# A change to a kernel

A Trainium2 kernel in Tile for eight cores. Each change is traced through the code before it is run; then its result is given, and at the end why.

## The inputs

From the reference program:

~~~python
D_MODEL = 1024
BATCH = 1
SEQ = 512
DEPTH = 2
N_MIXERS = 2
N_A_LAYERS = (DEPTH + 1) // 2
N_B_LAYERS = DEPTH // 2
CONV_KERNEL = 31
POOL_WINDOWS = (2, 4, 8, 16)
N_POOL_GROUPS = len(POOL_WINDOWS)
POOL_GROUP_DIM = D_MODEL // N_POOL_GROUPS
D_FF = ((8 * D_MODEL // 3 + 127) // 128) * 128
FFN_CONV_KERNEL = 3
RMS_EPS = 1e-6
LN_EPS = 1e-5
kernel_name = "hybrid_conformerconv_msnpool_convffn"
_drawn_inputs = setup_float32
def setup_float32(seed: int = 0) -> dict:
    key = jax.random.key(0)
    ks = jax.random.split(key, 24)
    f32 = jnp.float32
    D, G, Cg = D_MODEL, N_POOL_GROUPS, POOL_GROUP_DIM
    nrm = lambda k, shape, sc: jax.random.normal(k, shape, f32) * sc
    gain = lambda k, shape: 1.0 + 0.05 * jax.random.normal(k, shape, f32)
    return {
        "x": jax.random.normal(ks[0], (BATCH, SEQ, D), f32),
        "norm_mix": gain(ks[1], (DEPTH, D)),
        "norm_ffn": gain(ks[2], (DEPTH, D)),
        "conv_w_pw1": nrm(ks[3], (N_A_LAYERS, D, 2 * D), D ** -0.5),
        "conv_b_pw1": nrm(ks[4], (N_A_LAYERS, 2 * D), 0.02),
        "conv_w_dw": nrm(ks[5], (N_A_LAYERS, CONV_KERNEL, D), CONV_KERNEL ** -0.5),
        "conv_b_dw": nrm(ks[6], (N_A_LAYERS, D), 0.02),
        "conv_ln_g": gain(ks[7], (N_A_LAYERS, D)),
        "conv_ln_b": nrm(ks[8], (N_A_LAYERS, D), 0.02),
        "conv_w_pw2": nrm(ks[9], (N_A_LAYERS, D, D), D ** -0.5),
        "conv_b_pw2": nrm(ks[10], (N_A_LAYERS, D), 0.02),
        "pool_w": nrm(ks[11], (N_B_LAYERS, G, Cg, Cg), Cg ** -0.5),
        "pool_b": nrm(ks[12], (N_B_LAYERS, D), 0.02),
        "pool_scale": gain(ks[13], (N_B_LAYERS, D)),
        "ffn_w_up": nrm(ks[14], (DEPTH, D, 2 * D_FF), D ** -0.5),
        "ffn_w_dw": nrm(ks[15], (DEPTH, FFN_CONV_KERNEL, D_FF), FFN_CONV_KERNEL ** -0.5),
        "ffn_b_dw": nrm(ks[16], (DEPTH, D_FF), 0.02),
        "ffn_w_down": nrm(ks[17], (DEPTH, D_FF, D), D_FF ** -0.5),
        "final_norm": gain(ks[18], (D,)),
    }
def setup_float32(seed=0):
    import zlib
    import numpy as np
    out = dict(_drawn_inputs(seed))
    spreads = {}
    factors = {'conv_b_pw1': 4.253,
     'conv_ln_b': 5.035,
     'conv_b_pw2': 3.193,
     'pool_b': 4.289,
     'ffn_b_dw': 4.644}
    for name, (base, spread) in spreads.items():
        noise = np.random.default_rng([zlib.crc32(name.encode()), seed]).standard_normal(out[name].shape)
        drawn = base * np.exp(spread * noise) if base else spread * noise
        out[name] = __import__('jax').numpy.asarray(drawn.astype(out[name].dtype))
    for name, factor in factors.items():
        out[name] = (out[name] * factor).astype(out[name].dtype)
    return out
def setup_inputs():
    return {k: jnp.asarray(v).astype(jnp.bfloat16) for k, v in setup_float32(0).items()}
~~~

## The kernel

This version passes the check below.

~~~python
from concourse import mybir
import concourse.bass as bass
BF = mybir.dt.bfloat16
F32 = mybir.dt.float32
I32 = mybir.dt.int32
ALU = mybir.AluOpType
ACT = mybir.ActivationFunctionType
NCH = 2
D = 1024
S = 512
P = 128
KT = 8
FFC = 352
MT = [(0, 128), (128, 128), (256, 96)]
TW = S // NCH
TS = TW // 8
HALO = 16
RMS_EPS = 1e-6
LN_EPS = 1e-5
WINS = (2, 4, 8, 16)
ALL = ("core_a", "core_b", "hbm")
def input_shard_spec():
    return {
        "conv_w_dw": (None, None, ALL),
        "conv_b_dw": (None, ALL),
        "ffn_w_dw": (None, None, ALL),
        "ffn_b_dw": (None, ALL),
        "ffn_w_down": (None, ALL, None),
    }
def kernel(tc, ins, outs):
    nc = tc.nc
    out = outs[0]
    x = ins["x"]
    pid = nc.partition_id()
    with (
        tc.sbuf_pool(name="w", bufs=1) as wp,
        tc.sbuf_pool(name="a", bufs=1) as ap_,
        tc.sbuf_pool(name="t", bufs=2) as tp,
        tc.psum_pool(name="pu", bufs=4) as pu,
        tc.psum_pool(name="pd", bufs=2) as pd,
        tc.psum_pool(name="pt", bufs=2) as pt,
    ):
        xo = wp.tile([NCH * TS, D], BF, name="xo")
        for c in range(NCH):
            nc.sync.dma_start(out=xo[c * TS:(c + 1) * TS, :], in_=x[0, bass.ds(pid * TS + c * TW, TS), :])
        pa = wp.tile([P, P], BF, name="pa")
        nc.vector.memset(pa[:], 0.0)
        nc.scalar.dma_start(out=pa[0:16, :], in_=ins["norm_mix"].rearrange("l (k p) -> (l k) p", p=P))
        nc.scalar.dma_start(out=pa[16:47, :], in_=ins["conv_w_dw"][0])
        nc.gpsimd.dma_start(out=pa[47:48, :], in_=ins["conv_b_dw"][0:1, :])
        nc.gpsimd.dma_start(out=pa[48:49, :], in_=ins["conv_b_pw1"][0:1, bass.ds(pid * P, P)])
        nc.gpsimd.dma_start(out=pa[49:50, :], in_=ins["conv_b_pw1"][0:1, bass.ds(pid * P + D, P)])
        w1 = wp.tile([P, KT, 2, P], BF, name="w1")
        for h in range(2):
            nc.sync.dma_start(
                out=w1[:, :, h, :],
                in_=ins["conv_w_pw1"][0, :, bass.ds(pid * P + h * D, P)].rearrange("(k p) e -> p k e", p=P))
        pb = wp.tile([P, P], BF, name="pb")
        nc.vector.memset(pb[:], 0.0)
        r8 = lambda n: ins[n].rearrange("l (k p) -> (l k) p", p=P)
        for i, n in enumerate(["conv_ln_g", "conv_ln_b", "conv_b_pw2", "pool_b", "pool_scale"]):
            nc.scalar.dma_start(out=pb[8 * i:8 * i + 8, :], in_=r8(n))
        nc.scalar.dma_start(out=pb[40:56, :], in_=r8("norm_ffn"))
        nc.scalar.dma_start(out=pb[56:64, :], in_=ins["final_norm"].rearrange("(k p) -> k p", p=P))
        fw = ins["ffn_w_dw"]
        fb = ins["ffn_b_dw"]
        for m, (m0, mw) in enumerate(MT):
            nc.scalar.dma_start(out=pb[64 + 8 * m:70 + 8 * m, 0:mw], in_=fw[:, :, m0:m0 + mw].rearrange("l t f -> (l t) f"))
            nc.scalar.dma_start(out=pb[70 + 8 * m:72 + 8 * m, 0:mw], in_=fb[:, m0:m0 + mw])
        w2 = wp.tile([P, KT, D], BF, name="w2")
        nc.sync.dma_start(out=w2[:], in_=ins["conv_w_pw2"][0].rearrange("(k p) e -> p k e", p=P))
        wup, wdn = [], []
        for l in range(2):
            wu = wp.tile([P, KT, 2, FFC], BF, name=f"wup{l}")
            wd = wp.tile([P, 3, D], BF, name=f"wdn{l}")
            wup.append(wu)
            wdn.append(wd)
        def load_ffn(l):
            for h in range(2):
                nc.sync.dma_start(
                    out=wup[l][:, :, h, :],
                    in_=ins["ffn_w_up"][l, :, bass.ds(pid * FFC + h * 2816, FFC)].rearrange("(k p) f -> p k f", p=P))
            for m, (m0, mw) in enumerate(MT):
                nc.sync.dma_start(out=wdn[l][0:mw, m, :], in_=ins["ffn_w_down"][l, m0:m0 + mw, :])
        load_ffn(0)
        pw = wp.tile([P, 4, 2, 256], BF, name="pw")
        nc.sync.dma_start(out=pw[:], in_=ins["pool_w"][0].rearrange("g (k p) e -> p g k e", p=P))
        load_ffn(1)
        ident = wp.tile([P, P], BF, name="ident")
        nc.gpsimd.memset(ident[:], 1.0)
        nc.gpsimd.affine_select(out=ident[:], in_=ident[:], compare_op=ALU.is_equal, fill=0.0, base=0,
                                pattern=[[-1, P]], channel_multiplier=1)
        ones = wp.tile([P, P], BF, name="ones")
        nc.vector.memset(ones[:], 1.0 / D)
        ict = wp.tile([P, 4, 2 * TS], F32, name="ict")
        for g, w in enumerate(WINS):
            nc.vector.memset(ict[:, g, :], 1.0 / w)
            for t in range(w - 1):
                nc.vector.memset(ict[:, g, t:t + 1], 1.0 / (t + 1))
        def params(src, name):
            ps = pt.tile([P, P], BF, name="pst")
            nc.tensor.transpose(ps[:], src[:], ident[:])
            o = wp.tile([P, P], F32, name=name)
            nc.vector.tensor_copy(o[:], ps[:])
            return o
        prA = params(pa, "prA")
        gmix = [prA[:, 0:8], prA[:, 8:16]]
        wdw = prA[:, 16:47]
        bdw = prA[:, 47:48]
        b1h = wp.tile([P, 2], F32, name="b1h")
        nc.vector.tensor_scalar(b1h[:], prA[:, 48:50], 0.5, None, ALU.mult)
        def bc(col, w):
            return col.unsqueeze(2).to_broadcast([P, KT, w])
        def bk(row, w, k=KT):
            return row.unsqueeze(1).to_broadcast([P, k, w])
        def meansq(sq, w):
            ps = pt.tile([P, w], F32, name="pst")
            for k in range(KT):
                nc.tensor.matmul(ps[:], ones[:], sq[:, k, :], start=(k == 0), stop=(k == KT - 1))
            return ps
        def rnorm(xt, gcol, w, odt, name):
            sq = tp.tile([P, KT, w], BF, name="sq")
            nc.scalar.activation(sq[:], xt, ACT.Square)
            ps = meansq(sq, w)
            xg = tp.tile([P, KT, w], F32, name="xg")
            nc.vector.tensor_tensor(xg[:], xt, bc(gcol, w), ALU.mult)
            r = rsqrt(ps, RMS_EPS, w)
            h = tp.tile([P, KT, w], odt, name=name)
            nc.vector.tensor_tensor(h[:], xg[:], bk(r[:], w), ALU.mult)
            return h
        def rsqrt(ps, eps, w):
            v = tp.tile([P, w], F32, name="rv")
            nc.vector.tensor_scalar(v[:], ps[:], eps, None, ALU.add)
            y = tp.tile([P, w], F32, name="ry")
            yi = y[:].bitcast(I32)
            nc.vector.tensor_scalar(yi, v[:].bitcast(I32), 1, None, ALU.logical_shift_right)
            nc.vector.tensor_scalar(yi, yi, -1.0, float(0x5F3759DF), ALU.mult, ALU.add)
            a = tp.tile([P, w], F32, name="ra")
            for _ in range(2):
                nc.vector.tensor_tensor(a[:], y[:], y[:], ALU.mult)
                nc.vector.scalar_tensor_tensor(a[:], a[:], -0.5, v[:], ALU.mult, ALU.mult)
                nc.vector.scalar_tensor_tensor(y[:], a[:], 1.5, y[:], ALU.add, ALU.mult)
            return y
        H0 = [ap_.tile([P, 8, KT, TS], BF, name=f"H0_{c}") for c in range(NCH)]
        U = [ap_.tile([P, 8, TS], BF, name=f"U_{c}") for c in range(NCH)]
        H1 = [[ap_.tile([P, 8, KT, TS], BF, name=f"H1_{l}_{c}") for c in range(NCH)] for l in range(2)]
        NPC = 2
        MPP = KT // NPC
        WD = [TS + HALO, TS]
        RCV = [[[ap_.tile([P, 8, MPP, WD[l]], BF, name=f"rcv{l}_{c}_{q}") for q in range(NPC)]
                for c in range(NCH)] for l in range(2)]
        Y = [ap_.tile([P, 8, 256], BF, name=f"Y_{c}") for c in range(NCH)]
        allb = [t[:] for t in H0 + U + H1[0] + H1[1] + Y] + [t[:] for l in RCV for c in l for t in c]
        nsem = NCH * (1 + 1 + 2 + 2 * NPC + 1)
        with tc.collective(replica_groups=[list(range(8))], shared_outs=allb, sems=nsem) as cc:
            sems = list(cc.sems)
            def send(dst, src, **kw):
                s = sems.pop()
                inc = cc.remote_dma_broadcast_einops(dst, src, remote_sem=s, **kw)
                cc.wait_inc(s, inc, acquire=[dst])
            AG = "R p (k t) -> S p R (k t)"
            def allgather(dst, h):
                send(dst[:].rearrange("p r k t -> p r (k t)"), h[:].rearrange("p k t -> p (k t)"),
                     repeat="R p f -> S p R f")
            xT = ap_.tile([P, KT, NCH * TS], F32, name="xT")
            ps = pt.tile([P, KT, NCH * TS], BF, name="pst")
            for k in range(KT):
                nc.tensor.transpose(ps[:, k, :], xo[:, k * P:(k + 1) * P], ident[0:NCH * TS, 0:NCH * TS])
            nc.vector.tensor_copy(xT[:], ps[:])
            for c in range(NCH):
                h = rnorm(xT[:, :, c * TS:(c + 1) * TS], gmix[0], TS, BF, "h")
                allgather(H0[c], h)
            prB = params(pb, "prB")
            lng, lnb, b2, plb, pls = [prB[:, 8 * i:8 * i + 8] for i in range(5)]
            gffn = [prB[:, 40:48], prB[:, 48:56]]
            gfin = prB[:, 56:64]
            fdw = [[[prB[:, 64 + 8 * m + 3 * l + t:65 + 8 * m + 3 * l + t] for t in range(3)] for m in range(3)] for l in range(2)]
            fdb = [[prB[:, 70 + 8 * m + l:71 + 8 * m + l] for m in range(3)] for l in range(2)]
            diag = wp.tile([P, 31, P], BF, name="diag")
            for k in range(31):
                nc.vector.tensor_scalar(diag[:, k, :], ident[:], wdw[:, k:k + 1], None, ALU.mult)
            sb = wp.tile([P, KT], F32, name="sb")
            nc.vector.tensor_tensor(sb[:], plb, pls, ALU.mult)
            xb = ap_.tile([P, KT, NCH * TS], F32, name="xb")
            nc.vector.tensor_tensor(xb[:], xT[:], bc(b2, NCH * TS), ALU.add)
            ub = ap_.tile([P, 30 + S], BF, name="ub")
            nc.vector.memset(ub[:, 0:30], 0.0)
            def conv_a(c):
                pa_ = pu.tile([P, TW], F32, name="up")
                pg = pu.tile([P, TW], F32, name="up")
                for h, pp in enumerate((pa_, pg)):
                    for k in range(KT):
                        nc.tensor.matmul(pp[:], w1[:, k, h, :], H0[c][:, :, k, :], start=(k == 0), stop=(k == KT - 1))
                ah = tp.tile([P, TW], F32, name="ah")
                nc.scalar.activation(ah[:], pa_[:], ACT.Identity, bias=b1h[:, 0:1], scale=0.5)
                th = tp.tile([P, TW], F32, name="th")
                nc.scalar.activation(th[:], pg[:], ACT.Tanh, bias=b1h[:, 1:2], scale=0.5)
                nc.vector.scalar_tensor_tensor(ub[:, 30 + c * TW:30 + (c + 1) * TW], th[:], 1.0, ah[:], ALU.add, ALU.mult)
                pc = pd.tile([P, TW], F32, name="dn")
                for k in range(31):
                    nc.tensor.matmul(pc[:], diag[:, k, :], ub[:, c * TW + k:c * TW + k + TW], start=(k == 0), stop=(k == 30))
                v = tp.tile([P, TW], BF, name="v")
                nc.scalar.activation(v[:], pc[:], ACT.Identity, bias=bdw)
                send(U[c][:], v[:].rearrange("p (s t) -> p s t", s=8), rearrange="R p S t -> S p R t")
            x1 = [ap_.tile([P, KT, TS + HALO], F32, name=f"x1_{c}") for c in range(NCH)]
            def conv_b(c):
                u = U[c]
                mean = meansq(u, TS)
                dl = tp.tile([P, KT, TS], F32, name="dl")
                nc.vector.tensor_tensor(dl[:], u[:], bk(mean[:], TS), ALU.subtract)
                sq = tp.tile([P, KT, TS], BF, name="sq")
                nc.scalar.activation(sq[:], dl[:], ACT.Square)
                ps = meansq(sq, TS)
                nc.vector.tensor_tensor(dl[:], dl[:], bc(lng, TS), ALU.mult)
                r = rsqrt(ps, LN_EPS, TS)
                nc.vector.tensor_tensor(dl[:], dl[:], bk(r[:], TS), ALU.mult)
                nc.vector.tensor_tensor(dl[:], dl[:], bc(lnb, TS), ALU.add)
                vv = tp.tile([P, KT, TS], BF, name="vv")
                nc.scalar.activation(vv[:], dl[:], ACT.Silu)
                po = pt.tile([P, KT, TS], F32, name="pst")
                for m in range(KT):
                    for k in range(KT):
                        nc.tensor.matmul(po[:, m, :], w2[:, k, m * P:(m + 1) * P], vv[:, k, :], start=(k == 0), stop=(k == KT - 1))
                nc.vector.memset(x1[c][:, :, 0:HALO], 0.0)
                nc.vector.tensor_tensor(x1[c][:, :, HALO:], po[:], xb[:, :, c * TS:(c + 1) * TS], ALU.add)
                h = rnorm(x1[c][:, :, HALO:], gffn[0], TS, BF, "h")
                allgather(H1[0][c], h)
            acts = [ap_.tile([P, 3, 2 + S], BF, name=f"act{l}") for l in range(2)]
            for l in range(2):
                nc.vector.memset(acts[l][:, :, 0:2], 0.0)
            snds = {}
            def ffn(l, c, xres):
                H = H1[l][c]
                act = acts[l]
                hid = tp.tile([P, 3, TW], BF, name="hid")
                o = 2 + c * TW
                for m, (m0, mw) in enumerate(MT):
                    pA = pu.tile([P, TW], F32, name="up")
                    pG = pu.tile([P, TW], F32, name="up")
                    for h, pp in enumerate((pA, pG)):
                        for k in range(KT):
                            nc.tensor.matmul(pp[0:mw, :], wup[l][:, k, h, m0:m0 + mw], H[:, :, k, :],
                                             start=(k == 0), stop=(k == KT - 1))
                    nc.scalar.activation(act[0:mw, m, o:o + TW], pA[0:mw, :], ACT.Identity)
                    t0 = tp.tile([P, TW], F32, name="t0")
                    nc.vector.tensor_scalar(t0[0:mw, :], act[0:mw, m, o:o + TW], fdw[l][m][2][0:mw], fdb[l][m][0:mw], ALU.mult, ALU.add)
                    nc.vector.scalar_tensor_tensor(t0[0:mw, :], act[0:mw, m, o - 1:o - 1 + TW], fdw[l][m][1][0:mw], t0[0:mw, :], ALU.mult, ALU.add)
                    nc.vector.scalar_tensor_tensor(t0[0:mw, :], act[0:mw, m, o - 2:o - 2 + TW], fdw[l][m][0][0:mw], t0[0:mw, :], ALU.mult, ALU.add)
                    sg = tp.tile([P, TW], F32, name="sg")
                    nc.scalar.activation(sg[0:mw, :], t0[0:mw, :], ACT.Silu)
                    nc.vector.tensor_tensor(hid[0:mw, m, :], pG[0:mw, :], sg[0:mw, :], ALU.mult)
                W = WD[l]
                hl = W - TS
                snd = tp.tile([P, 9, KT, W], BF, name=f"snd{l}")
                snds[l, c] = snd
                if hl:
                    if c == 0:
                        nc.vector.memset(snd[:, 0, :, 0:hl], 0.0)
                    else:
                        nc.vector.tensor_copy(snd[:, 0, :, 0:hl], snds[l, c - 1][:, 8, :, 0:hl])
                mp = 512 // TW
                for q in range(NPC):
                    for mm in range(q * MPP, (q + 1) * MPP, mp):
                        pq = pd.tile([P, mp, TW], F32, name="dn")
                        for j in range(mp):
                            for k, (m0, mw) in enumerate(MT):
                                nc.tensor.matmul(pq[:, j, :], wdn[l][0:mw, k, (mm + j) * P:(mm + j + 1) * P], hid[0:mw, k, :],
                                                 start=(k == 0), stop=(k == 2))
                        src = pq[:].rearrange("p m (s t) -> p s m t", s=8)
                        nc.scalar.copy(snd[:, 0:8, mm:mm + mp, hl:], src)
                        if hl:
                            nc.vector.tensor_copy(snd[:, 1:9, mm:mm + mp, 0:hl], src[:, :, :, TS - hl:])
                    if hl:
                        tgt = snd[:, bass.ds(pid + 1, 1), q * MPP:(q + 1) * MPP, 0:hl].squeeze(1)
                        nc.vector.tensor_tensor(tgt, tgt, xres[:, q * MPP:(q + 1) * MPP, TS:TS + hl], ALU.add)
                    send(RCV[l][c][q][:], snd[:, 0:8, q * MPP:(q + 1) * MPP, :], rearrange="R p S m w -> S p R m w")
            def reduce(l, c, xres, name):
                W = WD[l]
                xo_ = tp.tile([P, KT, W], F32, name=name)
                for q in range(NPC):
                    ps = pt.tile([P, MPP, W], F32, name="pst")
                    for r in range(8):
                        nc.tensor.matmul(ps[:], ident[:], RCV[l][c][q][:, r, :, :], start=(r == 0), stop=(r == 7))
                    nc.vector.tensor_tensor(xo_[:, q * MPP:(q + 1) * MPP, :], ps[:], xres[:, q * MPP:(q + 1) * MPP, :], ALU.add)
                return xo_
            x3 = [ap_.tile([P, KT, TS], F32, name=f"x3_{c}") for c in range(NCH)]
            ic = ap_.tile([P, 4, TS], F32, name="ic")
            nc.vector.tensor_scalar(ic[:], ict[:, :, bass.ds((pid + 7) // 8 * TS, TS)], 1.0, None, ALU.mult)
            def pool_mix(c):
                W = TS + HALO
                x2 = reduce(0, c, x1[c][:], "x2")
                h = rnorm(x2[:], gmix[1], W, F32, "hp")
                xs = tp.tile([P, KT, TS], F32, name="xs")
                nc.vector.tensor_tensor(xs[:], x2[:, :, HALO:], bc(sb[:], TS), ALU.add)
                Sm = tp.tile([P, KT, TS], F32, name="Sm")
                cur = h
                for i, sh in enumerate((1, 2, 4, 8)):
                    k0 = 2 * i
                    nc.vector.tensor_tensor(Sm[:, k0:k0 + 2, :], cur[:, k0:k0 + 2, HALO:], cur[:, k0:k0 + 2, HALO - sh:W - sh], ALU.add)
                    if i < 3:
                        nx = tp.tile([P, KT, W], F32, name=f"win{i}")
                        lo = 2 * sh - 1
                        nc.vector.tensor_tensor(nx[:, k0 + 2:, lo:], cur[:, k0 + 2:, lo:], cur[:, k0 + 2:, lo - sh:W - sh], ALU.add)
                        cur = nx
                pin = tp.tile([P, KT, TS], BF, name="pin")
                if c == 0:
                    for g in range(4):
                        nc.vector.tensor_tensor(Sm[:, 2 * g:2 * g + 2, :], Sm[:, 2 * g:2 * g + 2, :], bk(ic[:, g, :], TS, 2), ALU.mult)
                    nc.vector.tensor_tensor(pin[:], Sm[:], h[:, :, HALO:], ALU.subtract)
                else:
                    for g, w in enumerate(WINS):
                        nc.vector.scalar_tensor_tensor(pin[:, 2 * g:2 * g + 2, :], Sm[:, 2 * g:2 * g + 2, :], 1.0 / w,
                                                       h[:, 2 * g:2 * g + 2, HALO:], ALU.mult, ALU.subtract)
                po = pt.tile([P, KT, TS], F32, name="pst")
                for m in range(KT):
                    for k in range(2):
                        nc.tensor.matmul(po[:, m, :], pw[:, m // 2, k, (m % 2) * P:(m % 2 + 1) * P], pin[:, m // 2 * 2 + k, :],
                                         start=(k == 0), stop=(k == 1))
                nc.vector.tensor_tensor(x3[c][:], po[:], bc(pls, TS), ALU.mult)
                nc.vector.tensor_tensor(x3[c][:], x3[c][:], xs[:], ALU.add)
                hh = rnorm(x3[c][:], gffn[1], TS, BF, "h")
                allgather(H1[1][c], hh)
            def final(c):
                x4 = reduce(1, c, x3[c][:], "x4")
                y = rnorm(x4[:], gfin, TS, BF, "h")
                ps = pt.tile([P, 2, P], BF, name="pst")
                for k in range(KT):
                    q = k // 2
                    nc.tensor.transpose(ps[q * TS:(q + 1) * TS, k % 2, :], y[:, k, :], ident[:])
                yt = tp.tile([P, 256], BF, name="yt")
                nc.vector.tensor_copy(yt[:], ps[:].rearrange("t k p -> t (k p)"))
                send(Y[c][:], yt[:], repeat="R t d -> S t R d")
                for q in range(4):
                    nc.sync.dma_start(
                        out=out[0, c * TW:(c + 1) * TW, q * 256:(q + 1) * 256].rearrange("(r t) d -> t r d", r=8),
                        in_=Y[c][q * TS:(q + 1) * TS, :, :])
            for c in range(NCH):
                conv_a(c)
            for c in range(NCH):
                conv_b(c)
            ffn(0, 0, x1[0])
            for c in range(1, NCH):
                pool_mix(c - 1)
                ffn(0, c, x1[c])
            ffn(1, 0, None)
            pool_mix(NCH - 1)
            for c in range(1, NCH):
                final(c - 1)
                ffn(1, c, None)
            final(NCH - 1)
~~~

## The check

Each version is built for the chip and then run in the instruction-level simulator with its race detector on. The run must end, and the outputs must be finite and agree with the reference within bounds. A version can fail by a data race, a semaphore race, a deadlock, NaN or inf, wrong values, a read of memory that it has not written, or a refusal by the build. The simulator fills memory that was never written with NaN and refuses most reads of bytes that still belong to an earlier tile. Tile gives a tile its slot at its first write; tiles of one tag take their slots in the order in which the code first writes them, while other ready work may be reordered; a deadlock over slots is found when the kernel is built.

## Change 1, to the kernel above

~~~diff
--- before.py
+++ after.py
@@ -1,5 +1,7 @@
 from concourse import mybir
 import concourse.bass as bass
+import ml_dtypes
+import numpy as np
 BF = mybir.dt.bfloat16
 F32 = mybir.dt.float32
 I32 = mybir.dt.int32
@@ -43,49 +45,61 @@
         xo = wp.tile([NCH * TS, D], BF, name="xo")
         for c in range(NCH):
             nc.sync.dma_start(out=xo[c * TS:(c + 1) * TS, :], in_=x[0, bass.ds(pid * TS + c * TW, TS), :])
-        pa = wp.tile([P, P], BF, name="pa")
-        nc.vector.memset(pa[:], 0.0)
-        nc.scalar.dma_start(out=pa[0:16, :], in_=ins["norm_mix"].rearrange("l (k p) -> (l k) p", p=P))
-        nc.scalar.dma_start(out=pa[16:47, :], in_=ins["conv_w_dw"][0])
-        nc.gpsimd.dma_start(out=pa[47:48, :], in_=ins["conv_b_dw"][0:1, :])
-        nc.gpsimd.dma_start(out=pa[48:49, :], in_=ins["conv_b_pw1"][0:1, bass.ds(pid * P, P)])
-        nc.gpsimd.dma_start(out=pa[49:50, :], in_=ins["conv_b_pw1"][0:1, bass.ds(pid * P + D, P)])
+        SYNC = mybir.DependencyInfo(mybir.DependencyClass.Sync, mybir.DependencyReason.DATA)
+        def after(later, earlier, why):
+            tc.add_manual_dep(later.ins, earlier.ins.name, SYNC, reason=why)
         w1 = wp.tile([P, KT, 2, P], BF, name="w1")
         for h in range(2):
             nc.sync.dma_start(
                 out=w1[:, :, h, :],
                 in_=ins["conv_w_pw1"][0, :, bass.ds(pid * P + h * D, P)].rearrange("(k p) e -> p k e", p=P))
+        pa = wp.tile([P, P], BF, name="pa")
+        nc.vector.memset(pa[:], 0.0)
+        nc.scalar.dma_start(out=pa[0:16, :], in_=ins["norm_mix"].rearrange("l (k p) -> (l k) p", p=P))
+        nc.scalar.dma_start(out=pa[16:47, :], in_=ins["conv_w_dw"][0])
+        nc.scalar.dma_start(out=pa[47:48, :], in_=ins["conv_b_dw"][0:1, :])
+        nc.sync.dma_start(out=pa[48:50, :], in_=ins["conv_b_pw1"][0].rearrange("(h e) -> h e", h=2)[:, bass.ds(pid * P, P)])
         pb = wp.tile([P, P], BF, name="pb")
         nc.vector.memset(pb[:], 0.0)
         r8 = lambda n: ins[n].rearrange("l (k p) -> (l k) p", p=P)
         for i, n in enumerate(["conv_ln_g", "conv_ln_b", "conv_b_pw2", "pool_b", "pool_scale"]):
             nc.scalar.dma_start(out=pb[8 * i:8 * i + 8, :], in_=r8(n))
         nc.scalar.dma_start(out=pb[40:56, :], in_=r8("norm_ffn"))
-        nc.scalar.dma_start(out=pb[56:64, :], in_=ins["final_norm"].rearrange("(k p) -> k p", p=P))
         fw = ins["ffn_w_dw"]
         fb = ins["ffn_b_dw"]
         for m, (m0, mw) in enumerate(MT):
             nc.scalar.dma_start(out=pb[64 + 8 * m:70 + 8 * m, 0:mw], in_=fw[:, :, m0:m0 + mw].rearrange("l t f -> (l t) f"))
             nc.scalar.dma_start(out=pb[70 + 8 * m:72 + 8 * m, 0:mw], in_=fb[:, m0:m0 + mw])
         w2 = wp.tile([P, KT, D], BF, name="w2")
-        nc.sync.dma_start(out=w2[:], in_=ins["conv_w_pw2"][0].rearrange("(k p) e -> p k e", p=P))
-        wup, wdn = [], []
-        for l in range(2):
-            wu = wp.tile([P, KT, 2, FFC], BF, name=f"wup{l}")
-            wd = wp.tile([P, 3, D], BF, name=f"wdn{l}")
-            wup.append(wu)
-            wdn.append(wd)
-        def load_ffn(l):
-            for h in range(2):
-                nc.sync.dma_start(
-                    out=wup[l][:, :, h, :],
-                    in_=ins["ffn_w_up"][l, :, bass.ds(pid * FFC + h * 2816, FFC)].rearrange("(k p) f -> p k f", p=P))
-            for m, (m0, mw) in enumerate(MT):
-                nc.sync.dma_start(out=wdn[l][0:mw, m, :], in_=ins["ffn_w_down"][l, m0:m0 + mw, :])
-        load_ffn(0)
+        wup = [wp.tile([P, KT, 2, FFC], BF, name=f"wup{l}") for l in range(2)]
+        wdn = [wp.tile([P, 3, D], BF, name=f"wdn{l}") for l in range(2)]
         pw = wp.tile([P, 4, 2, 256], BF, name="pw")
-        nc.sync.dma_start(out=pw[:], in_=ins["pool_w"][0].rearrange("g (k p) e -> p g k e", p=P))
-        load_ffn(1)
+        plsb = wp.tile([P, D], BF, name="plsb")
+        gfb = wp.tile([P, 256], BF, name="gfb")
+        queue = []
+        def big(out_, in_, *gates):
+            d = nc.sync.dma_start(out=out_, in_=in_)
+            if len(queue) >= 2:
+                after(d, queue[-2], "two weight loads in flight")
+            for g in gates:
+                after(d, g, "exchange first")
+            queue.append(d)
+        def load_w2(*gates):
+            for i in range(4):
+                big(w2[:, 2 * i:2 * i + 2, :], ins["conv_w_pw2"][0, 256 * i:256 * (i + 1), :].rearrange("(k p) e -> p k e", p=P), *gates)
+        def load_up(l, *gates):
+            for i in range(2):
+                for h in range(2):
+                    big(wup[l][:, 4 * i:4 * i + 4, h, :],
+                        ins["ffn_w_up"][l, 512 * i:512 * (i + 1), bass.ds(pid * FFC + h * 2816, FFC)].rearrange("(k p) f -> p k f", p=P), *gates)
+        def load_dn(l):
+            big(wdn[l][:, 0:2, :], ins["ffn_w_down"][l, 0:256, :].rearrange("(k p) e -> p k e", p=P))
+            big(wdn[l][0:96, 2, :], ins["ffn_w_down"][l, 256:352, :])
+        def load_pool():
+            big(pw[:], ins["pool_w"][0].rearrange("g (k p) e -> p g k e", p=P))
+            big(plsb[:], ins["pool_scale"][0:1, :].partition_broadcast(P))
+            for q in range(4):
+                big(gfb[q * TS:(q + 1) * TS, :], ins["final_norm"][q * 256:(q + 1) * 256].unsqueeze(0).partition_broadcast(TS))
         ident = wp.tile([P, P], BF, name="ident")
         nc.gpsimd.memset(ident[:], 1.0)
         nc.gpsimd.affine_select(out=ident[:], in_=ident[:], compare_op=ALU.is_equal, fill=0.0, base=0,
@@ -103,6 +117,29 @@
             o = wp.tile([P, P], F32, name=name)
             nc.vector.tensor_copy(o[:], ps[:])
             return o
+        eps = {}
+        for e in (RMS_EPS, LN_EPS):
+            hi = float(np.float32(e).astype(ml_dtypes.bfloat16))
+            t = wp.tile([2, P], BF, name=f"eps{len(eps)}")
+            nc.gpsimd.memset(t[:], e - hi)
+            nc.gpsimd.memset(t[0:1, :], hi)
+            eps[e] = t
+        one2 = wp.tile([2, 64], BF, name="one2")
+        nc.gpsimd.memset(one2[:], 1.0)
+        NT = NCH * TS
+        xsq = wp.tile([NT, D], BF, name="xsq")
+        ss = wp.tile([NT, 1], F32, name="ss")
+        nc.scalar.activation(xsq[:], xo[:], ACT.Square, scale=1.0 / 32, accum_out=ss[:])
+        rs = wp.tile([NT, 1], F32, name="rs")
+        nc.gpsimd.tensor_scalar(rs[:], ss[:], RMS_EPS, -0.5, ALU.add, ALU.pow)
+        hx = wp.tile([NT, D], BF, name="hx")
+        nc.vector.tensor_scalar(hx[:], xo[:], rs[:], None, ALU.mult)
+        xps = pt.tile([P, KT, NT], BF, name="pst")
+        for k in range(KT):
+            nc.tensor.transpose(xps[:, k, :], hx[:, k * P:(k + 1) * P], ident[0:NT, 0:NT])
+        hxT = [wp.tile([P, KT, TS], BF, name=f"hxT{c}") for c in range(NCH)]
+        for c in range(NCH):
+            nc.vector.tensor_copy(hxT[c][:], xps[:, :, c * TS:(c + 1) * TS])
         prA = params(pa, "prA")
         gmix = [prA[:, 0:8], prA[:, 8:16]]
         wdw = prA[:, 16:47]
@@ -113,34 +150,29 @@
             return col.unsqueeze(2).to_broadcast([P, KT, w])
         def bk(row, w, k=KT):
             return row.unsqueeze(1).to_broadcast([P, k, w])
-        def meansq(sq, w):
+        def meansq(sq, w, e=None):
             ps = pt.tile([P, w], F32, name="pst")
+            if e:
+                nc.tensor.matmul(ps[:], eps[e][:], one2[:, 0:w], start=True, stop=False)
             for k in range(KT):
-                nc.tensor.matmul(ps[:], ones[:], sq[:, k, :], start=(k == 0), stop=(k == KT - 1))
+                nc.tensor.matmul(ps[:], ones[:], sq[:, k, :], start=(k == 0 and not e), stop=(k == KT - 1))
             return ps
-        def rnorm(xt, gcol, w, odt, name):
-            sq = tp.tile([P, KT, w], BF, name="sq")
-            nc.scalar.activation(sq[:], xt, ACT.Square)
-            ps = meansq(sq, w)
-            xg = tp.tile([P, KT, w], F32, name="xg")
-            nc.vector.tensor_tensor(xg[:], xt, bc(gcol, w), ALU.mult)
-            r = rsqrt(ps, RMS_EPS, w)
-            h = tp.tile([P, KT, w], odt, name=name)
-            nc.vector.tensor_tensor(h[:], xg[:], bk(r[:], w), ALU.mult)
-            return h
-        def rsqrt(ps, eps, w):
-            v = tp.tile([P, w], F32, name="rv")
-            nc.vector.tensor_scalar(v[:], ps[:], eps, None, ALU.add)
+        def rsqrt(ps, w):
             y = tp.tile([P, w], F32, name="ry")
-            yi = y[:].bitcast(I32)
-            nc.vector.tensor_scalar(yi, v[:].bitcast(I32), 1, None, ALU.logical_shift_right)
-            nc.vector.tensor_scalar(yi, yi, -1.0, float(0x5F3759DF), ALU.mult, ALU.add)
+            nc.vector.tensor_scalar(y[:].bitcast(I32), ps[:].bitcast(I32), -0.5, float(0x5F3759DF), ALU.mult, ALU.add)
             a = tp.tile([P, w], F32, name="ra")
             for _ in range(2):
                 nc.vector.tensor_tensor(a[:], y[:], y[:], ALU.mult)
-                nc.vector.scalar_tensor_tensor(a[:], a[:], -0.5, v[:], ALU.mult, ALU.mult)
+                nc.vector.scalar_tensor_tensor(a[:], a[:], -0.5, ps[:], ALU.mult, ALU.mult)
                 nc.vector.scalar_tensor_tensor(y[:], a[:], 1.5, y[:], ALU.add, ALU.mult)
             return y
+        def rnorm(xt, w, odt, name):
+            sq = tp.tile([P, KT, w], BF, name="sq")
+            nc.scalar.activation(sq[:], xt, ACT.Square)
+            r = rsqrt(meansq(sq, w, RMS_EPS), w)
+            h = tp.tile([P, KT, w], odt, name=name)
+            nc.vector.tensor_tensor(h[:], xt, bk(r[:], w), ALU.mult)
+            return h
         H0 = [ap_.tile([P, 8, KT, TS], BF, name=f"H0_{c}") for c in range(NCH)]
         U = [ap_.tile([P, 8, TS], BF, name=f"U_{c}") for c in range(NCH)]
         H1 = [[ap_.tile([P, 8, KT, TS], BF, name=f"H1_{l}_{c}") for c in range(NCH)] for l in range(2)]
@@ -149,33 +181,45 @@
         WD = [TS + HALO, TS]
         RCV = [[[ap_.tile([P, 8, MPP, WD[l]], BF, name=f"rcv{l}_{c}_{q}") for q in range(NPC)]
                 for c in range(NCH)] for l in range(2)]
+        XH = [ap_.tile([P, 9, KT, HALO], BF, name=f"xh_{c}") for c in range(NCH)]
         Y = [ap_.tile([P, 8, 256], BF, name=f"Y_{c}") for c in range(NCH)]
-        allb = [t[:] for t in H0 + U + H1[0] + H1[1] + Y] + [t[:] for l in RCV for c in l for t in c]
-        nsem = NCH * (1 + 1 + 2 + 2 * NPC + 1)
+        allb = [t[:] for t in H0 + U + XH + H1[0] + H1[1] + Y] + [t[:] for l in RCV for c in l for t in c]
+        nsem = NCH * (1 + 1 + 1 + 2 + 3 * NPC + 1)
         with tc.collective(replica_groups=[list(range(8))], shared_outs=allb, sems=nsem) as cc:
             sems = list(cc.sems)
             def send(dst, src, **kw):
                 s = sems.pop()
                 inc = cc.remote_dma_broadcast_einops(dst, src, remote_sem=s, **kw)
                 cc.wait_inc(s, inc, acquire=[dst])
-            AG = "R p (k t) -> S p R (k t)"
+                return cc.last_trigger
             def allgather(dst, h):
-                send(dst[:].rearrange("p r k t -> p r (k t)"), h[:].rearrange("p k t -> p (k t)"),
+                return send(dst[:].rearrange("p r k t -> p r (k t)"), h[:].rearrange("p k t -> p (k t)"),
                      repeat="R p f -> S p R f")
-            xT = ap_.tile([P, KT, NCH * TS], F32, name="xT")
-            ps = pt.tile([P, KT, NCH * TS], BF, name="pst")
+            gates = [allgather(H0[c], hxT[c]) for c in range(NCH)]
+            load_w2(gates[-1])
+            load_up(0)
+            load_dn(0)
+            load_pool()
             for k in range(KT):
-                nc.tensor.transpose(ps[:, k, :], xo[:, k * P:(k + 1) * P], ident[0:NCH * TS, 0:NCH * TS])
+                nc.vector.tensor_scalar(w1[:, k, :, :], w1[:, k, :, :], gmix[0][:, k:k + 1], None, ALU.mult)
+            xT = ap_.tile([P, KT, NT], F32, name="xT")
+            ps = pt.tile([P, KT, NT], BF, name="pst")
+            for k in range(KT):
+                nc.tensor.transpose(ps[:, k, :], xo[:, k * P:(k + 1) * P], ident[0:NT, 0:NT])
             nc.vector.tensor_copy(xT[:], ps[:])
-            for c in range(NCH):
-                h = rnorm(xT[:, :, c * TS:(c + 1) * TS], gmix[0], TS, BF, "h")
-                allgather(H0[c], h)
             prB = params(pb, "prB")
             lng, lnb, b2, plb, pls = [prB[:, 8 * i:8 * i + 8] for i in range(5)]
             gffn = [prB[:, 40:48], prB[:, 48:56]]
-            gfin = prB[:, 56:64]
             fdw = [[[prB[:, 64 + 8 * m + 3 * l + t:65 + 8 * m + 3 * l + t] for t in range(3)] for m in range(3)] for l in range(2)]
             fdb = [[prB[:, 70 + 8 * m + l:71 + 8 * m + l] for m in range(3)] for l in range(2)]
+            def fold_up(l):
+                for k in range(KT):
+                    nc.vector.tensor_scalar(wup[l][:, k, :, :], wup[l][:, k, :, :], gffn[l][:, k:k + 1], None, ALU.mult)
+            def fold_pool():
+                for g in range(4):
+                    for k in range(2):
+                        nc.vector.scalar_tensor_tensor(pw[:, g, k, :], pw[:, g, k, :], gmix[1][:, 2 * g + k:2 * g + k + 1],
+                                                       plsb[:, g * 256:(g + 1) * 256], ALU.mult, ALU.mult)
             diag = wp.tile([P, 31, P], BF, name="diag")
             for k in range(31):
                 nc.vector.tensor_scalar(diag[:, k, :], ident[:], wdw[:, k:k + 1], None, ALU.mult)
@@ -221,15 +265,25 @@
                 for m in range(KT):
                     for k in range(KT):
                         nc.tensor.matmul(po[:, m, :], w2[:, k, m * P:(m + 1) * P], vv[:, k, :], start=(k == 0), stop=(k == KT - 1))
-                nc.vector.memset(x1[c][:, :, 0:HALO], 0.0)
                 nc.vector.tensor_tensor(x1[c][:, :, HALO:], po[:], xb[:, :, c * TS:(c + 1) * TS], ALU.add)
-                h = rnorm(x1[c][:, :, HALO:], gffn[0], TS, BF, "h")
-                allgather(H1[0][c], h)
+                xl = tp.tile([P, KT, HALO], BF, name="xl")
+                nc.gpsimd.tensor_copy(xl[:], x1[c][:, :, TS:])
+                return xl, rnorm(x1[c][:, :, HALO:], TS, BF, "h0")
+            def conv_s(c, xl, h):
+                t = allgather(H1[0][c], h)
+                send(XH[c][:, 1:9, :, :].rearrange("p r k t -> p r (k t)"), xl[:].rearrange("p k t -> p (k t)"),
+                     repeat="R p f -> S p R f")
+                if c == 0:
+                    nc.gpsimd.memset(XH[c][:, 0, :, :], 0.0)
+                else:
+                    nc.gpsimd.tensor_copy(XH[c][:, 0, :, :], XH[c - 1][:, 8, :, :])
+                nc.gpsimd.tensor_copy(x1[c][:, :, 0:HALO], XH[c][:, bass.ds(pid, 1), :, :].squeeze(1))
+                return t
             acts = [ap_.tile([P, 3, 2 + S], BF, name=f"act{l}") for l in range(2)]
             for l in range(2):
                 nc.vector.memset(acts[l][:, :, 0:2], 0.0)
             snds = {}
-            def ffn(l, c, xres):
+            def ffn(l, c):
                 H = H1[l][c]
                 act = acts[l]
                 hid = tp.tile([P, 3, TW], BF, name="hid")
@@ -243,37 +297,33 @@
                                              start=(k == 0), stop=(k == KT - 1))
                     nc.scalar.activation(act[0:mw, m, o:o + TW], pA[0:mw, :], ACT.Identity)
                     t0 = tp.tile([P, TW], F32, name="t0")
-                    nc.vector.tensor_scalar(t0[0:mw, :], act[0:mw, m, o:o + TW], fdw[l][m][2][0:mw], fdb[l][m][0:mw], ALU.mult, ALU.add)
+                    nc.scalar.activation(t0[0:mw, :], pA[0:mw, :], ACT.Identity, bias=fdb[l][m][0:mw], scale=fdw[l][m][2][0:mw])
                     nc.vector.scalar_tensor_tensor(t0[0:mw, :], act[0:mw, m, o - 1:o - 1 + TW], fdw[l][m][1][0:mw], t0[0:mw, :], ALU.mult, ALU.add)
                     nc.vector.scalar_tensor_tensor(t0[0:mw, :], act[0:mw, m, o - 2:o - 2 + TW], fdw[l][m][0][0:mw], t0[0:mw, :], ALU.mult, ALU.add)
                     sg = tp.tile([P, TW], F32, name="sg")
                     nc.scalar.activation(sg[0:mw, :], t0[0:mw, :], ACT.Silu)
                     nc.vector.tensor_tensor(hid[0:mw, m, :], pG[0:mw, :], sg[0:mw, :], ALU.mult)
-                W = WD[l]
-                hl = W - TS
-                snd = tp.tile([P, 9, KT, W], BF, name=f"snd{l}")
+                hl = WD[l] - TS
+                snd = ap_.tile([P, 9, KT, TS], BF, name=f"snd{l}_{c}")
                 snds[l, c] = snd
                 if hl:
                     if c == 0:
-                        nc.vector.memset(snd[:, 0, :, 0:hl], 0.0)
+                        nc.gpsimd.memset(snd[:, 0, :, TS - hl:], 0.0)
                     else:
-                        nc.vector.tensor_copy(snd[:, 0, :, 0:hl], snds[l, c - 1][:, 8, :, 0:hl])
+                        nc.gpsimd.tensor_copy(snd[:, 0, :, TS - hl:], snds[l, c - 1][:, 8, :, TS - hl:])
                 mp = 512 // TW
                 for q in range(NPC):
+                    ms = slice(q * MPP, (q + 1) * MPP)
                     for mm in range(q * MPP, (q + 1) * MPP, mp):
                         pq = pd.tile([P, mp, TW], F32, name="dn")
                         for j in range(mp):
                             for k, (m0, mw) in enumerate(MT):
                                 nc.tensor.matmul(pq[:, j, :], wdn[l][0:mw, k, (mm + j) * P:(mm + j + 1) * P], hid[0:mw, k, :],
                                                  start=(k == 0), stop=(k == 2))
-                        src = pq[:].rearrange("p m (s t) -> p s m t", s=8)
-                        nc.scalar.copy(snd[:, 0:8, mm:mm + mp, hl:], src)
-                        if hl:
-                            nc.vector.tensor_copy(snd[:, 1:9, mm:mm + mp, 0:hl], src[:, :, :, TS - hl:])
+                        nc.scalar.copy(snd[:, 1:9, mm:mm + mp, :], pq[:].rearrange("p m (s t) -> p s m t", s=8))
+                    send(RCV[l][c][q][:, :, :, hl:], snd[:, 1:9, ms, :], rearrange="R p S m w -> S p R m w")
                     if hl:
-                        tgt = snd[:, bass.ds(pid + 1, 1), q * MPP:(q + 1) * MPP, 0:hl].squeeze(1)
-                        nc.vector.tensor_tensor(tgt, tgt, xres[:, q * MPP:(q + 1) * MPP, TS:TS + hl], ALU.add)
-                    send(RCV[l][c][q][:], snd[:, 0:8, q * MPP:(q + 1) * MPP, :], rearrange="R p S m w -> S p R m w")
+                        send(RCV[l][c][q][:, :, :, 0:hl], snd[:, 0:8, ms, TS - hl:], rearrange="R p S m w -> S p R m w")
             def reduce(l, c, xres, name):
                 W = WD[l]
                 xo_ = tp.tile([P, KT, W], F32, name=name)
@@ -289,9 +339,9 @@
             def pool_mix(c):
                 W = TS + HALO
                 x2 = reduce(0, c, x1[c][:], "x2")
-                h = rnorm(x2[:], gmix[1], W, F32, "hp")
+                h = rnorm(x2[:], W, F32, "hp")
                 xs = tp.tile([P, KT, TS], F32, name="xs")
-                nc.vector.tensor_tensor(xs[:], x2[:, :, HALO:], bc(sb[:], TS), ALU.add)
+                nc.gpsimd.tensor_tensor(xs[:], x2[:, :, HALO:], bc(sb[:], TS), ALU.add)
                 Sm = tp.tile([P, KT, TS], F32, name="Sm")
                 cur = h
                 for i, sh in enumerate((1, 2, 4, 8)):
@@ -316,35 +366,40 @@
                     for k in range(2):
                         nc.tensor.matmul(po[:, m, :], pw[:, m // 2, k, (m % 2) * P:(m % 2 + 1) * P], pin[:, m // 2 * 2 + k, :],
                                          start=(k == 0), stop=(k == 1))
-                nc.vector.tensor_tensor(x3[c][:], po[:], bc(pls, TS), ALU.mult)
-                nc.vector.tensor_tensor(x3[c][:], x3[c][:], xs[:], ALU.add)
-                hh = rnorm(x3[c][:], gffn[1], TS, BF, "h")
-                allgather(H1[1][c], hh)
+                nc.vector.tensor_tensor(x3[c][:], po[:], xs[:], ALU.add)
+                return rnorm(x3[c][:], TS, BF, "h1")
             def final(c):
                 x4 = reduce(1, c, x3[c][:], "x4")
-                y = rnorm(x4[:], gfin, TS, BF, "h")
+                y = rnorm(x4[:], TS, BF, "h2")
                 ps = pt.tile([P, 2, P], BF, name="pst")
                 for k in range(KT):
                     q = k // 2
                     nc.tensor.transpose(ps[q * TS:(q + 1) * TS, k % 2, :], y[:, k, :], ident[:])
                 yt = tp.tile([P, 256], BF, name="yt")
-                nc.vector.tensor_copy(yt[:], ps[:].rearrange("t k p -> t (k p)"))
+                nc.vector.tensor_tensor(yt[:], ps[:].rearrange("t k p -> t (k p)"), gfb[:], ALU.mult)
                 send(Y[c][:], yt[:], repeat="R t d -> S t R d")
                 for q in range(4):
                     nc.sync.dma_start(
                         out=out[0, c * TW:(c + 1) * TW, q * 256:(q + 1) * 256].rearrange("(r t) d -> t r d", r=8),
                         in_=Y[c][q * TS:(q + 1) * TS, :, :])
-            for c in range(NCH):
-                conv_a(c)
-            for c in range(NCH):
-                conv_b(c)
-            ffn(0, 0, x1[0])
-            for c in range(1, NCH):
-                pool_mix(c - 1)
-                ffn(0, c, x1[c])
-            ffn(1, 0, None)
-            pool_mix(NCH - 1)
-            for c in range(1, NCH):
-                final(c - 1)
-                ffn(1, c, None)
-            final(NCH - 1)
+            conv_a(0)
+            cb0 = conv_b(0)
+            conv_a(1)
+            fold_up(0)
+            conv_s(0, *cb0)
+            cb1 = conv_b(1)
+            g = conv_s(1, *cb1)
+            load_up(1, g)
+            load_dn(1)
+            fold_pool()
+            ffn(0, 0)
+            h0 = pool_mix(0)
+            ffn(0, 1)
+            allgather(H1[1][0], h0)
+            fold_up(1)
+            h1 = pool_mix(1)
+            allgather(H1[1][1], h1)
+            ffn(1, 0)
+            final(0)
+            ffn(1, 1)
+            final(1)
~~~

### Trace

1. The diff, hunk by hunk.
 - Imports `ml_dtypes` and `np`.
 - Loads: `pa` moves after `w1`. Its rows 48:50 become one sync DMA. `pb` rows 56:64 lose `final_norm`. Weight loads become `big(...)` calls gated through `after`. New tiles are `plsb` and `gfb`.
 - New `eps`, `one2`, `xsq`, `ss`, `rs`, `hx`, `hxT`: the first norm is done with tokens on partitions, and `xps` takes a `pst` slot.
 - `meansq` gains `e`, `rsqrt` loses its `eps` parameter, and `rnorm` loses `gcol`.
 - `XH` is added, `nsem` changes, and `send` returns `cc.last_trigger`. Gains are folded into `w1`, `wup` and `pw`.
 - `conv_b` is cut in two at its tail, and `conv_s` is new.
 - `ffn`: `t0` starts on ScalarE, `snd` moves to pool `a`, and RCV is sent in two parts.
 - `pool_mix`, `final` and the driver order change.

2. Constants. TW = 256, TS = 32, HALO = 16, WD = [48, 32], MPP = 4. The new `nsem` is 2*(1+1+1+2+6+1) = 24. Pops: H0 2, U 2, XH 2, H1 4, RCV layer 0 2*2*2 = 8, RCV layer 1 2*2 = 4, Y 2. That is 24, so `sems.pop()` never meets an empty list.

3. Early parameters. `pa[48:50, :]` takes `conv_b_pw1` viewed as (h e) with columns pid*128 onward, so row 48 is the first half and row 49 the offset-D half. These match the old two loads. Rows 50:128 stay zero from the memset. In `pb`, rows 56:64 are now only zero, and `gfin` was their only reader; it is removed. Nothing unwritten is read.

4. First norm. `xo` is [64, 1024] and `Square` with scale 1/32 gives x²/1024, so `ss` is the mean of squares. `rs` is (ss + eps)^-0.5 on GpSimd over SBUF operands; PSUM is not involved. The Trainium skill does not say whether that engine takes `ALU.pow`, so no fault is drawn from it. `hx` is transposed into `xps`, [128, 8, 64] bf16 = 1024 bytes, inside one bank. Each `hxT[c]` copies its 32 columns, and both are written before `allgather(H0[c], hxT[c])`.

5. Does the fold of `gmix[0]` into `w1` agree with the dropped gain? `w1[:, k, :, :]` is scaled by column k of `gmix[0]`, and input feature k*128+p is on partition p, so it does. The fold is written ahead of `conv_a(0)`, and Tile orders it with the matmul reads through `w1`.

6. `meansq` with `e`. The first matmul has stationary `eps[e]` [2, 128] and moving `one2[:, 0:w]` [2, w] with `start=True`; the eight others use `start=False`. The sum is hi + (e - hi). The largest w is 48, below the 64 columns of `one2`. An accumulation group in one bank starting with a clearing matmul is what the Trainium skill's PSUM page asks for.

7. `rsqrt(ps, w)`. The seed is -0.5*int(ps) + 0x5F3759DF in one operation reading PSUM as int32; fp32 rounding of that integer leaves a seed close enough for two Newton steps. Each `scalar_tensor_tensor` has one PSUM tensor input, `ps`, so the two-PSUM-input limit is respected.

8. The signature has changed; which calls follow it? `rnorm` calls `rsqrt(meansq(sq, w, RMS_EPS), w)`, two arguments, which fits. The other caller is `conv_b`, whose old text is `ps = meansq(sq, TS)` and `r = rsqrt(ps, LN_EPS, TS)`. Does a hunk rewrite that line?

9. One hunk is `-149,33 +181,45`, ending at old line 181 and new line 225, on the `diag` `tensor_scalar`. The next is `-221,15 +265,25`, beginning at the context line `for m in range(KT):` of the w2 product. Between them lie old lines 182 to 220 and new lines 226 to 264, 39 in each. Counting the text: `sb` through the `ub` memset is 6 lines, `conv_a` is 17, `x1` is 1, and `def conv_b(c):` through `po = pt.tile(...)` is 15. That is 39, so the whole interval is carried over unchanged, `rsqrt(ps, LN_EPS, TS)` included.

10. Running it: the driver calls `conv_a(0)`, then `cb0 = conv_b(0)`. Inside, `mean`, `dl`, `sq` and `ps` are made, then `rsqrt` is called with three positional arguments against `def rsqrt(ps, w)`. No default, `*args` or second definition of `rsqrt` exists to absorb the third. Python raises a TypeError while the kernel is being traced, before any instruction runs. `eps[LN_EPS]` is built but no printed line reads it, which fits a call site left behind.

11. Halo exchange, for completeness. `XH[c]` slot r+1 holds core r's last 16 tokens, and `bass.ds(pid, 1)` picks core pid-1. Slot 0 is zero for c = 0 and `XH[0][:, 8]` for c = 1. That replaces the zeroed halo and the removed residual add into `tgt`; the values agree.

12. RCV in two parts. Columns hl: come from slots 1:9 and columns 0:hl from slots 0:8 at TS-hl = 16 onward. Slot 0 is filled at 16: and only that range is sent. For layer 1, hl = 0 and one send covers the width. All 48 columns are written before `reduce`.

13. Folds of layer gains. `fold_up(0)` precedes `ffn(0, 0)`, `fold_up(1)` precedes `ffn(1, 0)`, and `fold_pool` precedes `pool_mix(0)`; each follows its load in the code. `pw` is multiplied by `gmix[1]` per input feature and `plsb` per output feature, which replaces `bc(pls, TS)`. `gfb` row block q holds the 256 gains for the output columns of that block. No wrong value is seen.

14. Weighing. The exchanges, folds and semaphore count hold on paper. The stale three-argument call in `conv_b` is certain, independent of schedule, and is met while the program is still being constructed, ahead of any race, hang or number. The forecast is that the build does not complete, which falls under refusal by the build.

Verdict before the run: the build refuses it (chance of passing: 3 in 100).

### Result

The version was refused by the build.

~~~text
AssertionError: tensor_scalar on nc.gpsimd: op0=add and op1=pow must each be one of bypass, add, subtract, mult, max, min, is_equal, is_gt, is_ge, is_le, is_lt, the Pool engine's TENSOR_SCALAR op set (neuron-cc: NCC_IXCG966 "Instruction engine check failed (Pool)"; a bit-vector op pair is a Vector-engine-only form there, NCC_IBIR766). not_equal and the bit-vector ops run on nc.vector.tensor_scalar; divide, pow, mod and abs_max on neither engine's tensor_scalar
~~~

## Trying a fix

The message refuses the op pair of one Pool instruction: `op0=add` is in the printed set, `op1=pow` is not. The only printed `ALU.pow` is in the line that change 1 adds for `rs`, the inverse root of `ss + RMS_EPS`. The message also rules `pow` out on `nc.vector.tensor_scalar`, so moving that line to the other engine cures nothing. A repair must give the same [64, 1] value by permitted ops before `hx` reads `rs`. The bit seed and two Newton steps, already the kernel's own `rsqrt`, do so in place. Further on, as steps 8 to 10 found, `conv_b` still calls `rsqrt(ps, LN_EPS, TS)` against `def rsqrt(ps, w)`, which this refusal came ahead of. Its epsilon has to enter through `meansq(sq, TS, LN_EPS)`, or `eps[LN_EPS]` stays unused.

~~~diff
--- before.py
+++ after.py
@@ -132,5 +132,11 @@
         nc.scalar.activation(xsq[:], xo[:], ACT.Square, scale=1.0 / 32, accum_out=ss[:])
         rs = wp.tile([NT, 1], F32, name="rs")
-        nc.gpsimd.tensor_scalar(rs[:], ss[:], RMS_EPS, -0.5, ALU.add, ALU.pow)
+        nc.vector.tensor_scalar(ss[:], ss[:], RMS_EPS, None, ALU.add)
+        nc.vector.tensor_scalar(rs[:].bitcast(I32), ss[:].bitcast(I32), -0.5, float(0x5F3759DF), ALU.mult, ALU.add)
+        ra = wp.tile([NT, 1], F32, name="rsa")
+        for _ in range(2):
+            nc.vector.tensor_tensor(ra[:], rs[:], rs[:], ALU.mult)
+            nc.vector.scalar_tensor_tensor(ra[:], ra[:], -0.5, ss[:], ALU.mult, ALU.mult)
+            nc.vector.scalar_tensor_tensor(rs[:], ra[:], 1.5, rs[:], ALU.add, ALU.mult)
         hx = wp.tile([NT, D], BF, name="hx")
         nc.vector.tensor_scalar(hx[:], xo[:], rs[:], None, ALU.mult)
@@ -255,7 +261,7 @@
                 sq = tp.tile([P, KT, TS], BF, name="sq")
                 nc.scalar.activation(sq[:], dl[:], ACT.Square)
-                ps = meansq(sq, TS)
+                ps = meansq(sq, TS, LN_EPS)
                 nc.vector.tensor_tensor(dl[:], dl[:], bc(lng, TS), ALU.mult)
-                r = rsqrt(ps, LN_EPS, TS)
+                r = rsqrt(ps, TS)
                 nc.vector.tensor_tensor(dl[:], dl[:], bk(r[:], TS), ALU.mult)
                 nc.vector.tensor_tensor(dl[:], dl[:], bc(lnb, TS), ALU.add)
~~~

No `pow` remains, and both callers of `rsqrt` match its definition. Two Newton steps leave the error of `rs` far below bf16 rounding. The new tile is tiny, but the printed tiles already add up to about 220,000 bytes per partition, against about 208 KiB if the 16 KiB descriptor scratch is kept out. A refusal for space is the main risk. The kernel before the change comes to about 212,500. The manual dependencies on `cc.last_trigger` and the two-part sends are likewise untested. Chance of passing: 48 in 100.

The patched version was refused by the build.

~~~text
concourse._compat.FailWithoutRetryException: >3-D strided SBUF views are unsupported: after merging byte-dense free dims the operand must be at most 3-D (the DMA strides are already taken from the N-D view)
~~~

### A second try, on top of the first

The `pow` refusal is gone; a fault that it hid now shows. The message names no line, but the two RCV sends of `ffn` are likely its source. Each `RCV[l][c][q]` row is 48 wide in layer 0. Cutting it at `hl:` or `0:hl` leaves m and w no longer dense; `snd[:, 0:8, ms, TS - hl:]` keeps partition, r, m and w with no dense pair, four dimensions. Before change 1 the receive tile was whole and m, w of the source merged, giving three at most. A repair needs dense m, w on both sides and still two sends, so the halo gets its own send and receive tiles. `reduce` sums the two in separate PSUM tiles, since one bank would hold two clearing groups. Room comes from sharing `snd` between layers and dropping `xsq`.

~~~diff
--- before.py
+++ after.py
@@ -128,7 +128,7 @@
         nc.gpsimd.memset(one2[:], 1.0)
         NT = NCH * TS
-        xsq = wp.tile([NT, D], BF, name="xsq")
+        hx = wp.tile([NT, D], BF, name="hx")
         ss = wp.tile([NT, 1], F32, name="ss")
-        nc.scalar.activation(xsq[:], xo[:], ACT.Square, scale=1.0 / 32, accum_out=ss[:])
+        nc.scalar.activation(hx[:], xo[:], ACT.Square, scale=1.0 / 32, accum_out=ss[:])
         rs = wp.tile([NT, 1], F32, name="rs")
         nc.vector.tensor_scalar(ss[:], ss[:], RMS_EPS, None, ALU.add)
@@ -139,5 +139,4 @@
             nc.vector.scalar_tensor_tensor(ra[:], ra[:], -0.5, ss[:], ALU.mult, ALU.mult)
             nc.vector.scalar_tensor_tensor(rs[:], ra[:], 1.5, rs[:], ALU.add, ALU.mult)
-        hx = wp.tile([NT, D], BF, name="hx")
         nc.vector.tensor_scalar(hx[:], xo[:], rs[:], None, ALU.mult)
         xps = pt.tile([P, KT, NT], BF, name="pst")
@@ -186,9 +185,10 @@
         MPP = KT // NPC
         WD = [TS + HALO, TS]
-        RCV = [[[ap_.tile([P, 8, MPP, WD[l]], BF, name=f"rcv{l}_{c}_{q}") for q in range(NPC)]
+        RCH = [[ap_.tile([P, 8, MPP, HALO], BF, name=f"rch_{c}_{q}") for q in range(NPC)] for c in range(NCH)]
+        RCV = [[[ap_.tile([P, 8, MPP, TS], BF, name=f"rcv{l}_{c}_{q}") for q in range(NPC)]
                 for c in range(NCH)] for l in range(2)]
         XH = [ap_.tile([P, 9, KT, HALO], BF, name=f"xh_{c}") for c in range(NCH)]
         Y = [ap_.tile([P, 8, 256], BF, name=f"Y_{c}") for c in range(NCH)]
-        allb = [t[:] for t in H0 + U + XH + H1[0] + H1[1] + Y] + [t[:] for l in RCV for c in l for t in c]
+        allb = [t[:] for t in H0 + U + XH + H1[0] + H1[1] + Y] + [t[:] for l in RCV + [RCH] for c in l for t in c]
         nsem = NCH * (1 + 1 + 1 + 2 + 3 * NPC + 1)
         with tc.collective(replica_groups=[list(range(8))], shared_outs=allb, sems=nsem) as cc:
@@ -311,11 +311,12 @@
                     nc.vector.tensor_tensor(hid[0:mw, m, :], pG[0:mw, :], sg[0:mw, :], ALU.mult)
                 hl = WD[l] - TS
-                snd = ap_.tile([P, 9, KT, TS], BF, name=f"snd{l}_{c}")
-                snds[l, c] = snd
+                snd = ap_.tile([P, 8, KT, TS], BF, name=f"snd_{c}")
                 if hl:
+                    sh = ap_.tile([P, 9, KT, HALO], BF, name=f"sh_{c}")
+                    snds[l, c] = sh
                     if c == 0:
-                        nc.gpsimd.memset(snd[:, 0, :, TS - hl:], 0.0)
+                        nc.gpsimd.memset(sh[:, 0, :, :], 0.0)
                     else:
-                        nc.gpsimd.tensor_copy(snd[:, 0, :, TS - hl:], snds[l, c - 1][:, 8, :, TS - hl:])
+                        nc.gpsimd.tensor_copy(sh[:, 0, :, :], snds[l, c - 1][:, 8, :, :])
                 mp = 512 // TW
                 for q in range(NPC):
@@ -327,16 +328,24 @@
                                 nc.tensor.matmul(pq[:, j, :], wdn[l][0:mw, k, (mm + j) * P:(mm + j + 1) * P], hid[0:mw, k, :],
                                                  start=(k == 0), stop=(k == 2))
-                        nc.scalar.copy(snd[:, 1:9, mm:mm + mp, :], pq[:].rearrange("p m (s t) -> p s m t", s=8))
-                    send(RCV[l][c][q][:, :, :, hl:], snd[:, 1:9, ms, :], rearrange="R p S m w -> S p R m w")
+                        src = pq[:].rearrange("p m (s t) -> p s m t", s=8)
+                        nc.scalar.copy(snd[:, :, mm:mm + mp, :], src)
+                        if hl:
+                            nc.vector.tensor_copy(sh[:, 1:9, mm:mm + mp, :], src[:, :, :, TS - hl:])
+                    send(RCV[l][c][q][:], snd[:, :, ms, :], rearrange="R p S m w -> S p R m w")
                     if hl:
-                        send(RCV[l][c][q][:, :, :, 0:hl], snd[:, 0:8, ms, TS - hl:], rearrange="R p S m w -> S p R m w")
+                        send(RCH[c][q][:], sh[:, 0:8, ms, :], rearrange="R p S m w -> S p R m w")
             def reduce(l, c, xres, name):
                 W = WD[l]
                 xo_ = tp.tile([P, KT, W], F32, name=name)
                 for q in range(NPC):
-                    ps = pt.tile([P, MPP, W], F32, name="pst")
-                    for r in range(8):
-                        nc.tensor.matmul(ps[:], ident[:], RCV[l][c][q][:, r, :, :], start=(r == 0), stop=(r == 7))
-                    nc.vector.tensor_tensor(xo_[:, q * MPP:(q + 1) * MPP, :], ps[:], xres[:, q * MPP:(q + 1) * MPP, :], ALU.add)
+                    parts = [(RCV[l][c][q], W - TS, TS)]
+                    if W > TS:
+                        parts.append((RCH[c][q], 0, HALO))
+                    for rt, o, w in parts:
+                        ps = pt.tile([P, MPP, w], F32, name="pst")
+                        for r in range(8):
+                            nc.tensor.matmul(ps[:], ident[:], rt[:, r, :, :], start=(r == 0), stop=(r == 7))
+                        nc.vector.tensor_tensor(xo_[:, q * MPP:(q + 1) * MPP, o:o + w], ps[:],
+                                                xres[:, q * MPP:(q + 1) * MPP, o:o + w], ALU.add)
                 return xo_
             x3 = [ap_.tile([P, KT, TS], F32, name=f"x3_{c}") for c in range(NCH)]
~~~

Both sides of each send now have dense m, w, the form that the kernel before the change already built. The sends still number 24. The space total comes out about 160 bytes per partition below that of the passing kernel, so it should fit. New risks are the reuse of each `snd` slot in layer 1, which waits for the layer 0 send, and the detector's view of local writes to slot 0 of `XH`. Neither looks wrong, but nothing past the message has been run. Chance of passing: 66 in 100.

The patched version passed the check.

The pass confirms the patched version in the simulator; it was not run on a chip. The patch cures the faults and keeps the two-part send, with the halo part now going to `RCH`. Each `snd` slot is now shared by two layers, so layer 1's writes wait for layer 0's send. The space cuts and separate PSUM tiles were not tested alone. The reason given for the separate tiles, "since one bank would hold two clearing groups", is false: the second group would start after the first has ended, on other columns, and its first matmul clears written-bits, not data. `conv_b` already sums eight such groups one after another in its one `po` tile. "A repair needs dense m, w on both sides" is too strong: a send per m also leaves three dimensions, with more semaphores.

## Why change 1 failed

The rule for the first refusal comes from the message: each op of a Pool `tensor_scalar` has to be in its list. Before the change, the two-step Newton `rsqrt` on `nc.vector` kept these lines legal.

The second rule comes from the second message: an SBUF view taken by a send may keep at most three dimensions, the partition included, after its dense free ones merge. The message names no line. It speaks of DMA strides, and the only DMA operands that the passing patch changes are those of the RCV sends. The rule does not reach every engine operand: the kernel before the change built `nc.scalar.copy(snd[:, 0:8, mm:mm + mp, hl:], src)`, whose output keeps four dimensions in layer 0. Whole receive tiles and full-width source slices protected the old sends.

On a chip. The build refuses this version, so no program exists and nothing reaches a chip.

The trace in hindsight. The forecast was right. The refusal was reached by a wrong cause: the trace blamed the stale call in `conv_b`, while the builder stopped earlier. Step 4 had the deciding line in hand and closed it with "no fault is drawn from it".

Steps 8 to 10 are sound about another fault, and both 39-line counts hold. No run shows that error, as the build stopped first. The patched version has `meansq(sq, TS, LN_EPS)` and `rsqrt(ps, TS)`.

Step 12 followed which columns each RCV send carries and did not count the dimensions of the cut views. So "The exchanges, folds and semaphore count hold on paper" in step 14 passed over a further refusal, which showed once the first was gone.

Step 7 is false in "Each `scalar_tensor_tensor` has one PSUM tensor input": the second of the two reads `a` and `y` and has none.

To carry over. When a change moves arithmetic into one `tensor_scalar`, check each of its ops against the set that its engine accepts, and keep an op that has not been confirmed there open as a refusal risk; `pow` is refused in `tensor_scalar` on both `nc.gpsimd` and `nc.vector`. When a helper loses a parameter, check every caller, including those in lines the diff does not print. When a send is cut along its innermost dimension, count the dimensions left after dense ones merge, on both sides.
